# A change to a kernel

A Trainium2 kernel in Tile for eight cores. Each change is traced through the code before it is run; then its result is given, and at the end why.

## The inputs

From the reference program:

~~~python
D_MODEL = 2048
BATCH = 1
SEQ = 256
DEPTH = 2
CHUNK = 64
N_MIXERS = 2
N_LAYERS_A = (DEPTH + 1) // 2
N_LAYERS_B = DEPTH // 2
FOX_HEADS = 16
FOX_HEAD_DIM = D_MODEL // FOX_HEADS
FOX_QKV = FOX_HEADS * FOX_HEAD_DIM
FOX_IN = 3 * FOX_QKV + FOX_HEADS
FOX_Q_BLOCK = 128
FOX_FORGET_BIAS = 3.0
SWA_Q_HEADS = 32
SWA_KV_HEADS = 4
SWA_HEAD_DIM = D_MODEL // SWA_Q_HEADS
SWA_Q = SWA_Q_HEADS * SWA_HEAD_DIM
SWA_KV = SWA_KV_HEADS * SWA_HEAD_DIM
SWA_IN = SWA_Q + 2 * SWA_KV
SWA_WINDOW = 128
SWA_WIN_CHUNKS = SWA_WINDOW // CHUNK
ROPE_THETA = 10000.0
D_FF = 11 * D_MODEL // 4
CONV_WIDTH = 3
EPS = 1e-6
kernel_name = "fox_swa_sink_convglu_hybrid"
_drawn_inputs = setup_float32
def setup_float32(seed: int = 0) -> dict:
    key = jax.random.key(0)
    ks = jax.random.split(key, 17)
    def normal(k, shape, scale):
        return jax.random.normal(k, shape, jnp.float32) * scale
    out_scale = (2 * DEPTH) ** -0.5
    return {
        "x": normal(ks[0], (BATCH, SEQ, D_MODEL), 1.0),
        "attn_norm": 1.0 + normal(ks[1], (DEPTH, D_MODEL), 0.1),
        "ffn_norm": 1.0 + normal(ks[2], (DEPTH, D_MODEL), 0.1),
        "fox_w_in": normal(ks[3], (N_LAYERS_A, D_MODEL, FOX_IN), D_MODEL ** -0.5),
        "fox_f_bias": FOX_FORGET_BIAS + normal(ks[4], (N_LAYERS_A, FOX_HEADS), 0.5),
        "fox_q_norm": 1.0 + normal(ks[5], (N_LAYERS_A, FOX_HEAD_DIM), 0.1),
        "fox_k_norm": 1.0 + normal(ks[6], (N_LAYERS_A, FOX_HEAD_DIM), 0.1),
        "fox_w_out": normal(ks[7], (N_LAYERS_A, FOX_QKV, D_MODEL), FOX_QKV ** -0.5 * out_scale),
        "swa_w_in": normal(ks[8], (N_LAYERS_B, D_MODEL, SWA_IN), D_MODEL ** -0.5),
        "swa_q_norm": 1.0 + normal(ks[9], (N_LAYERS_B, SWA_HEAD_DIM), 0.1),
        "swa_k_norm": 1.0 + normal(ks[10], (N_LAYERS_B, SWA_HEAD_DIM), 0.1),
        "swa_sinks": normal(ks[11], (N_LAYERS_B, SWA_Q_HEADS), 0.5),
        "swa_w_out": normal(ks[12], (N_LAYERS_B, SWA_Q, D_MODEL), SWA_Q ** -0.5 * out_scale),
        "ffn_w_up": normal(ks[13], (DEPTH, D_MODEL, 2 * D_FF), D_MODEL ** -0.5),
        "ffn_conv_w": normal(ks[14], (DEPTH, CONV_WIDTH, D_FF), CONV_WIDTH ** -0.5),
        "ffn_conv_b": normal(ks[15], (DEPTH, D_FF), 0.02),
        "ffn_w_down": normal(ks[16], (DEPTH, D_FF, D_MODEL), D_FF ** -0.5 * out_scale),
    }
def setup_float32(seed=0):
    import zlib
    import numpy as np
    out = dict(_drawn_inputs(seed))
    spreads = {}
    factors = {'fox_q_norm': 3.259,
     'fox_k_norm': 3.726,
     'swa_q_norm': 7.133,
     'swa_k_norm': 7.045,
     'swa_sinks': 8.0,
     'ffn_conv_b': 6.973}
    for name, (base, spread) in spreads.items():
        noise = np.random.default_rng([zlib.crc32(name.encode()), seed]).standard_normal(out[name].shape)
        drawn = base * np.exp(spread * noise) if base else spread * noise
        out[name] = __import__('jax').numpy.asarray(drawn.astype(out[name].dtype))
    for name, factor in factors.items():
        out[name] = (out[name] * factor).astype(out[name].dtype)
    return out
def setup_inputs():
    return {k: jnp.asarray(v).astype(jnp.bfloat16) for k, v in setup_float32(0).items()}
~~~

## The kernel

This version passes the check below. Parts that the changes do not touch are left out, as marked.

~~~python
import numpy as np
import ml_dtypes
from concourse import mybir, bass
BF = mybir.dt.bfloat16
F16 = mybir.dt.float16
F32 = mybir.dt.float32
ACT = mybir.ActivationFunctionType
ALU = mybir.AluOpType
AX = mybir.AxisListType
EPS = 1e-6
D = 2048
NEG = -1e30
# ... lines 13 to 21 left out
def _consts():
    bf = ml_dtypes.bfloat16
    ident = np.eye(128, dtype=np.float32)
# ... lines 25 to 34 left out
    cb = np.concatenate([ident, trineg, negones, causal, swa_a, swa_b], axis=1).astype(bf)
# ... lines 36 to 42 left out
def kernel(tc, ins, outs):
# ... lines 44 to 46 left out
    cb_d = nc.inline_tensor(cb_np, name="cbf")
    cf_d = nc.inline_tensor(cf_np, name="cf32")
    groups = [list(range(8))]
    pid = nc.sync.partition_id()
    pidg = nc.gpsimd.partition_id()
    with (
        tc.sbuf_pool(name="w", bufs=1) as wp,
        tc.sbuf_pool(name="b", bufs=1) as bp,
        tc.sbuf_pool(name="t", bufs=2) as tp,
        tc.psum_pool(name="mm", bufs=5) as mmp,
        tc.psum_pool(name="sm", bufs=3) as smp,
    ):
        def scoped(label):
# ... lines 60 to 69 stand in the diff
            return smp.tile(shape, dt, name=name, tag="sm")
        o_dst = [bp.tile([128, 8, 256], BF, name=f"odst{h}") for h in range(2)]
        x_dst = [bp.tile([128, 8, 256], BF, name=f"xdst{h}") for h in range(2)]
        ag = [[bp.tile([128, 8, 256], BF, name=f"ag{h}{p}") for p in range(3)] for h in range(2)]
        s_dst = [bp.tile([128, 8, 1], F32, name=f"sdst{i}") for i in range(6)]
        shared = [t[:] for t in o_dst + x_dst + ag[0] + ag[1] + s_dst]
        cb = bp.tile([128, 896], BF, name="cb")
        ident16 = bp.tile([128, 128], F16, name="ident16")
        cf = bp.tile([128, 128], F32, name="cf")
        ident = cb[:, 0:128]
        trineg2 = cb[:, 128:384]
        trineg = cb[:, 128:256]
        causal = cb[:, 384:512]
# ... lines 83 to 89 stand in the diff
        sinkb = bp.tile([128, 4], BF, name="sinkb")
        gb = bp.tile([128, 2, 64], BF, name="gb")
        xown = bp.tile([128, 2, 256], BF, name="xown", tag="xtok0")
        ctab = bp.tile([128, 256], F32, name="ctab", tag="xtok1")
        wchain = []
        def wdma(o, i, gate=True):
            d = nc.sync.dma_start(out=o, in_=i)
            if gate and len(wchain) >= 2:
                tc.add_manual_dep(
                    d.ins, wchain[-2].ins.name,
                    mybir.DependencyInfo(mybir.DependencyClass.Sync, mybir.DependencyReason.DATA),
# ... lines 101 to 116 stand in the diff
            g.dma_start(out=xown[:], in_=ins["x"][0, :, bass.ds(pidg * 256, 256)].rearrange("(h p) f -> p h f", p=128))
            g.dma_start(out=cf[:], in_=cf_d[:, 0:128])
            g.dma_start(out=sinkb[:], in_=ins["swa_sinks"][0, bass.ds(pidg * 4, 4)].partition_broadcast(128))
            g.dma_start(out=gb[:, 0, :], in_=ins["swa_q_norm"][0, :].partition_broadcast(128))
            g.dma_start(out=gb[:, 1, :], in_=ins["swa_k_norm"][0, :].partition_broadcast(128))
            g.dma_start(out=ctab[:], in_=cf_d[:, 128:384])
        wfox = wp.tile([128, 16, 770], BF, name="wfox", tag="r1")
        fw = ins["fox_w_in"]
        for c in range(2):
            ks = slice(c * 8, c * 8 + 8)
# ... lines 127 to 133 stand in the diff
        wu = [[None] * 3 for _ in range(2)]
        wd = [None, None]
        def load_up(l):
            t0 = wp.tile([128, 16, 512], BF, name=f"wua{l}")
            t1 = wp.tile([128, 16, 512], BF, name="wub", tag="wub")
            t2 = wp.tile([128, 16, 448], BF, name="wuc", tag="wuc")
            def ld(t, o, col, n):
                for kk in range(2):
                    wdma(t[:, kk * 8:kk * 8 + 8, o:o + n], ins["ffn_w_up"][l, kk * 1024:(kk + 1) * 1024, bass.ds(pid * 704 + col, n)].rearrange("(k p) f -> p k f", p=128))
            ld(t0, 0, 0, 256)
# ... lines 144 to 151 stand in the diff
            for c, (j, ch) in enumerate(((0, 0), (1, 8), (2, 16), (3, 28), (4, 36))):
                wdma(wd[l][:, ch:ch + 8, :], src[j * 128:(j + 1) * 128])
                if j == 2:
                    s4 = src[640:704].rearrange("q (a b) f -> q a b f", b=2)
                    for b in range(2):
                        wdma(wd[l][64 * b:64 * b + 64, 24:28, :], s4[:, :, b, :])
        gconv = bp.tile([128, 6, 258], BF, name="gconv")
        nc.vector.memset(gconv[:, :, 0:2], 0.0)
        nc.vector.tensor_copy(ident16[:], ident)
        ones = bp.tile([128, 1], BF, name="ones")
        nc.vector.memset(ones[:], 1.0)
        mhalf = bp.tile([128, 8], F32, name="mhalf")
        nc.vector.memset(mhalf[:], -0.5)
        kz = [bp.tile([128, 2, 128], F16, name=f"kz{h}") for h in range(2)]
        vz = [bp.tile([128, 2, 128], BF, name=f"vz{h}") for h in range(2)]
        for h in range(2):
# ... lines 168 to 178 stand in the diff
            for t in range(6):
                n = 128 if t < 5 else 64
                nc.tensor.transpose(ps[0:n, t, :], crow[:, t * 128:t * 128 + n], ident[0:8, 0:8])
            nc.vector.tensor_copy(cprm[:, 0:5, :], ps[:, 0:5, :])
            nc.vector.tensor_copy(cprm[0:64, 5, :], ps[0:64, 5, :])
        def cw(l, j, t):
            return cprm[:, t, l * 3 + j:l * 3 + j + 1]
        def cbias(l, t):
            return cprm[:, t, 6 + l:7 + l]
        xT = wp.tile([128, 16, 256], F16, name="xT", tag="r3")
        @scoped('prep_x')
        def prep_x(h):
            hs = slice(h * 128, h * 128 + 128)
            xn = ag[h][1][:].rearrange("p r f -> p (r f)").bitcast(F16)
            ss = tp.tile([128, 1], F32, name="ssx")
            nc.scalar.activation(xn, xraw[h], ACT.Square, scale=float(D) ** -0.5, accum_out=ss[:])
            vx = tp.tile([128, 1], F32, name="vx0")
# ... lines 196 to 215 stand in the diff
            for h in range(2):
                for m in range(2):
                    nc.tensor.transpose(ps[:, m, h * 128:h * 128 + 128], xown[:, h, m * 128:m * 128 + 128], ident)
            nc.vector.tensor_copy(xres[:], ps[:])
        kT = bp.tile([128, 2, 256], F16, name="kT")
# ... lines 221 to 236 stand in the diff
            nk = 128 * (h + 1)
            ssq = tp.tile([128, 4], F32, name="ssq")
            junk = tp.tile([128, 128], BF, name="junkq")
            for i in range(4):
                nc.scalar.activation(junk[:], pq[:, i * 128:(i + 1) * 128], ACT.Square, accum_out=ssq[:, i:i + 1])
            vq = tp.tile([128, 4], F32, name="vq")
# ... lines 243 to 266 stand in the diff
            S = sm([128, 2, nk], name="S")
            for i in range(2):
                nc.tensor.matmul(S[:, i, :], lhsT=qT[:, i, :], rhs=kT[:, i, 0:nk], start=True, stop=False)
                for p in range(2):
                    if h == 1:
# ... lines 272 to 277 stand in the diff
            den = tp.tile([128, 2], F32, name="den")
            for i in range(2):
                nc.scalar.activation(P[:, i, :], S[:, i, :], ACT.Exp, bias=nm[:, i:i + 1], accum_out=den[:, i:i + 1])
            rden = tp.tile([128, 2], F32, name="rden")
            nc.vector.reciprocal(rden[:], den[:])
            for i in range(2):
                nc.vector.tensor_scalar(P[:, i, :], P[:, i, :], rden[:, i:i + 1], None, ALU.mult)
            nt = h + 1
            pp = sm([128, 2, nt, 128], F16, name="pp")
# ... lines 287 to 298 stand in the diff
        kzT = bp.tile([128, 2, 256], F16, name="kzT")
        T1 = [bp.tile([128, 5, 64], F16, name=f"T1{h}") for h in range(2)]
        T2 = [bp.tile([128, 5, 64], F16, name=f"T2{h}") for h in range(2)]
        def prep_swa():
            nc.vector.tensor_scalar(nsink[:], sinkb[:], -1.0, None, ALU.mult)
            nc.vector.tensor_scalar(gb[:, 0, :], gb[:, 0, :], 0.125, None, ALU.mult)
            for h in range(2):
                for T, c in ((T1, 0), (T2, 1)):
                    tab = ctab[:, (h * 2 + c) * 64:(h * 2 + c + 1) * 64]
                    nc.vector.tensor_tensor(T[h][:, 0:4, :], tab.unsqueeze(1).to_broadcast([128, 4, 64]), gb[:, 0, :].unsqueeze(1).to_broadcast([128, 4, 64]), ALU.mult)
                    nc.vector.tensor_tensor(T[h][:, 4, :], tab, gb[:, 1, :], ALU.mult)
        @scoped('swa_in')
        def swa_in(h, w):
            ps = mm([128, 384], name="psw")
            xd = x_dst[h][:].rearrange("p r f -> p (r f)")
# ... lines 314 to 319 stand in the diff
            nk = 128 * (h + 1)
            nt = h + 1
            sq = tp.tile([128, 320], BF, name="sq", tag="sq", bufs=1)
            nc.scalar.activation(sq[:], ps[:, 0:320], ACT.Square)
            ssq = tp.tile([128, 5], F32, name="ssq5")
            nc.vector.tensor_reduce(ssq[:], sq[:].rearrange("p (a b) -> p a b", b=64), AX.X, ALU.add)
            evx = tp.tile([128, 1], F32, name="evx")
            nc.vector.tensor_scalar(evx[:], vx, EPS, None, ALU.mult)
            vq = tp.tile([128, 5], F32, name="vq5")
            nc.vector.tensor_scalar(vq[:], ssq[:], 1.0 / 64, evx[:], ALU.mult, ALU.add)
# ... lines 330 to 334 left out
            m1 = tp.tile([128, 5, 64], F32, name="m1", tag="m1", bufs=1)
            m2 = tp.tile([128, 5, 64], F32, name="m2", tag="m2", bufs=1)
            nc.vector.tensor_tensor(m1[:], p3, T1[h][:], ALU.mult)
            nc.vector.tensor_tensor(m2[:], p3, T2[h][:], ALU.mult)
            qr = tp.tile([128, 5, 64], F16, name="qr", tag="qr", bufs=1)
            nc.vector.tensor_tensor(qr[:, :, 0:32], m1[:, :, 0:32], m2[:, :, 32:64], ALU.subtract)
            nc.vector.tensor_tensor(qr[:, :, 32:64], m1[:, :, 32:64], m2[:, :, 0:32], ALU.add)
            for i in range(2):
                nc.vector.tensor_scalar(kz[h][:, i, i * 64:i * 64 + 64], qr[:, 4, :], rq[:, 4:5], None, ALU.mult)
            pt = sm([128, 4, 128], F16, name="pts")
# ... lines 345 to 353 stand in the diff
                S = sm([128, 2, nk], name="Ssw")
                for i in range(2):
                    nc.tensor.matmul(S[:, i, :], lhsT=qT[:, pr, :], rhs=kzT[:, i, 0:nk], start=True, stop=False)
# ... lines 357 to 362 stand in the diff
            es = tp.tile([128, 4], F32, name="es")
            nc.vector.tensor_tensor(es[:], nm[:], nsink[:], ALU.subtract)
            nc.scalar.activation(es[:], es[:], ACT.Exp)
            P = tp.tile([128, 4, nk], F16, name="Psw", tag="P", bufs=1)
            den = tp.tile([128, 4], F32, name="den4")
            for i in range(4):
                nc.scalar.activation(P[:, i, :], Ss[i // 2][:, i % 2, :], ACT.Exp, bias=nm[:, i:i + 1], scale=rq[:, i:i + 1], accum_out=den[:, i:i + 1])
            nc.vector.tensor_tensor(den[:], den[:], es[:], ALU.add)
            rden = tp.tile([128, 4], F32, name="rden4")
            nc.vector.reciprocal(rden[:], den[:])
            for i in range(4):
                nc.vector.tensor_scalar(P[:, i, :], P[:, i, :], rden[:, i:i + 1], None, ALU.mult)
            pp = sm([128, 4, nt, 128], F16, name="pps")
# ... lines 376 to 381 stand in the diff
            po = sm([128, 2, 128], name="pos")
            for pr in range(2):
                n = 0
                for i in range(2):
# ... lines 386 to 391 stand in the diff
        @scoped('out_proj')
        def out_proj(h, w):
            hs = slice(h * 128, h * 128 + 128)
            ps = mm([128, 2, 128], name="pso")
            od = o_dst[h][:].rearrange("p r f -> p (r f)")
            for m in range(2):
# ... lines 398 to 416 stand in the diff
            rx = tp.tile([128, 1], F32, name="rx")
            nc.gpsimd.tensor_tensor(rx[:], vx[:], mhalf[:, 0:1], ALU.pow)
            return vx, rx
        @scoped('bcast_r')
        def bcast_r(rx):
# ... lines 422 to 464 stand in the diff
                for i in range(4 if half else 8):
                    yield p, (2 * i if half else i), q * 128, c0 + i
# ... lines 467 to 490 stand in the diff
            xtok[h] = bp.tile([128, 256], F32, name=f"xtok{h}", tag=f"xtok{h}")
            ps = sm([128, 2, 128], name="pxt")
# ... lines 493 to 498 stand in the diff
                s = sems.pop()
                n = cc.remote_dma_broadcast_einops(dst[:], src, remote_sem=s, repeat="R p f -> S p R f")
# ... lines 501 to 572 stand in the diff
~~~

## The check

Each version is built for the chip and then run in the instruction-level simulator with its race detector on. The run must end, and the outputs must be finite and agree with the reference within bounds. A version can fail by a data race, a semaphore race, a deadlock, NaN or inf, wrong values, a read of memory that it has not written, or a refusal by the build. The simulator fills memory that was never written with NaN and refuses most reads of bytes that still belong to an earlier tile. Tile gives a tile its slot at its first write; tiles of one tag take their slots in the order in which the code first writes them, while other ready work may be reordered; a deadlock over slots is found when the kernel is built.

## Change 1, to the kernel above

~~~diff
--- before.py
+++ after.py
@@ -60,10 +60,34 @@
             def deco(f):
                 def g(*a):
                     t = "".join(str(v) for v in a if isinstance(v, int))
-                    with nc.named_scope(f"{label}_{t}"):
-                        return f(*a)
+                    it = f(*a)
+                    while True:
+                        with nc.named_scope(f"{label}_{t}"):
+                            try:
+                                v = next(it)
+                            except StopIteration as e:
+                                return e.value
+                        yield v
                 return g
             return deco
+        def run(it):
+            while True:
+                try:
+                    next(it)
+                except StopIteration as e:
+                    return e.value
+        def weave(main, side):
+            done = [False, False]
+            val = [None, None]
+            while not all(done):
+                for i, it in enumerate((main, side)):
+                    if not done[i]:
+                        try:
+                            next(it)
+                        except StopIteration as e:
+                            done[i] = True
+                            val[i] = e.value
+            return val
         def mm(shape, dt=F32, name="mmt"):
             return mmp.tile(shape, dt, name=name, tag="mm")
         def sm(shape, dt=F32, name="smt"):
@@ -83,7 +107,7 @@
         swam = [cb[:, 512:640], cb[:, 640:896]]
         identf = cf[:, 0:128]
         xraw = [ag[h][0][:].rearrange("p r f -> p (r f)") for h in range(2)]
-        rows = bp.tile([26, 128], BF, name="rows")
+        rows = bp.tile([16, 128], BF, name="rows")
         crow = bp.tile([8, 704], BF, name="crow")
         fb = bp.tile([128, 2], BF, name="fb")
         nsink = bp.tile([128, 4], F32, name="nsink")
@@ -101,16 +125,18 @@
                     reason="pace",
                 )
             wchain.append(d)
+        g = nc.gpsimd
+        nc.scalar.dma_start(out=cb[:, 0:128], in_=cb_d[:, 0:128])
         nc.sync.dma_start(out=xraw[0], in_=ins["x"][0, 0:128, :])
-        nc.scalar.dma_start(out=cb[:], in_=cb_d[:, :])
+        nc.scalar.dma_start(out=rows[0:16, :], in_=ins["attn_norm"][0, :].rearrange("(a b) -> a b", b=128))
         nc.sync.dma_start(out=xraw[1], in_=ins["x"][0, 128:256, :])
-        g = nc.gpsimd
-        g.dma_start(out=rows[0:16, :], in_=ins["attn_norm"][0, :].rearrange("(a b) -> a b", b=128))
-        g.dma_start(out=rows[24:25, :], in_=ins["fox_q_norm"][0:1, :])
-        g.dma_start(out=rows[25:26, :], in_=ins["fox_k_norm"][0:1, :])
+        orow = bp.tile([10, 128], BF, name="orow")
         for i, nm in enumerate(("attn_norm", "ffn_norm")):
-            g.dma_start(out=rows[16 + 4 * i:20 + 4 * i, :], in_=ins[nm][:, bass.ds(pidg * 256, 256)].rearrange("l (a b) -> l a b", b=128))
+            g.dma_start(out=orow[4 * i:4 * i + 4, :], in_=ins[nm][:, bass.ds(pidg * 256, 256)].rearrange("l (a b) -> l a b", b=128))
+        g.dma_start(out=orow[8:9, :], in_=ins["fox_q_norm"][0:1, :])
+        g.dma_start(out=orow[9:10, :], in_=ins["fox_k_norm"][0:1, :])
         g.dma_start(out=fb[:], in_=ins["fox_f_bias"][0, bass.ds(pidg * 2, 2)].partition_broadcast(128))
+        g.dma_start(out=cb[:, 128:896], in_=cb_d[:, 128:896])
         def late_loads():
             g.dma_start(out=crow[0:6, :], in_=ins["ffn_conv_w"].rearrange("l j f -> (l j) f"))
             g.dma_start(out=crow[6:8, :], in_=ins["ffn_conv_b"][:, :])
@@ -127,7 +153,7 @@
             rs = slice(c * 1024, (c + 1) * 1024)
             for q in range(3):
                 wdma(wfox[:, ks, q * 256:(q + 1) * 256], fw[0, rs, bass.ds(pid * 256 + q * 2048, 256)].rearrange("(k p) f -> p k f", p=128), gate=False)
-            if c == 1:
+            if c == 0:
                 nc.sync.dma_start(out=wfox[:, :, 768:770], in_=fw[0, :, bass.ds(pid * 2 + 6144, 2)].rearrange("(k p) f -> p k f", p=128), allow_slow_non_contiguous=True)
         wo = [wp.tile([128, 16, 256], BF, name=f"wo{l}", tag="r2") for l in range(1)]
         wdma(wo[0][:], ins["fox_w_out"][0].rearrange("(k p) f -> p k f", p=128))
@@ -144,8 +170,9 @@
             ld(t0, 256, 5632, 256)
             ld(t1, 0, 256, 448)
             ld(t2, 0, 5632 + 256, 448)
-            nc.vector.tensor_copy(t1[:, :, 448:512], t2[:, :, 384:448])
             wu[l] = [t0, t1, t2]
+        def half_tile(l):
+            nc.vector.tensor_copy(wu[l][1][:, :, 448:512], wu[l][2][:, :, 384:448])
         def load_down(l):
             wd[l] = wp.tile([128, 44, 256], BF, name=f"wd{l}", **({"tag": "r1"} if l else {}))
             src = ins["ffn_w_down"][l].rearrange("(r q) f -> q r f", q=704)
@@ -168,11 +195,16 @@
             nc.vector.memset(kz[h][:], 0.0)
             nc.vector.memset(vz[h][:], 0.0)
         prm = bp.tile([128, 26], F32, name="prm")
-        prm_ps = sm([128, 26], BF, name="prmps")
-        nc.tensor.transpose(prm_ps[:], rows[:, :], ident[0:26, 0:26])
-        nc.vector.tensor_copy(prm[:], prm_ps[:])
         gqk = bp.tile([128, 1], F32, name="gqk")
-        nc.vector.scalar_tensor_tensor(gqk[:], prm[:, 24:25], 128.0 ** -0.5, prm[:, 25:26], ALU.mult, ALU.mult)
+        def prep_attn_norm():
+            prm_ps = sm([128, 16], BF, name="prmps")
+            nc.tensor.transpose(prm_ps[:], rows[:, :], ident[0:16, 0:16])
+            nc.vector.tensor_copy(prm[:, 0:16], prm_ps[:])
+        def prep_own_norm():
+            ps = sm([128, 10], BF, name="prmps2")
+            nc.tensor.transpose(ps[:], orow[:, :], ident[0:10, 0:10])
+            nc.vector.tensor_copy(prm[:, 16:26], ps[:])
+            nc.vector.scalar_tensor_tensor(gqk[:], prm[:, 24:25], 128.0 ** -0.5, prm[:, 25:26], ALU.mult, ALU.mult)
         cprm = bp.tile([128, 6, 8], F32, name="cprm")
         def prep_conv():
             ps = sm([128, 6, 8], BF, name="cprmps")
@@ -196,20 +228,20 @@
             nc.vector.tensor_scalar(vx[:], ss[:], EPS, None, ALU.add)
             rx = tp.tile([128, 1], F32, name="rx0")
             nc.gpsimd.tensor_tensor(rx[:], vx[:], mhalf[:, 0:1], ALU.pow)
+            yield
+            pss = []
             for b in range(2):
                 nc.vector.tensor_scalar(xn[:, b * 1024:(b + 1) * 1024], xraw[h][:, b * 1024:(b + 1) * 1024], rx[:], None, ALU.mult)
                 ps = mm([128, 8, 128], F16, name="xtp")
                 for k in range(8):
                     kk = b * 8 + k
                     nc.tensor.transpose(ps[:, k, :], xn[:, kk * 128:(kk + 1) * 128], ident16[:])
-                if b == 0:
-                    nc.vector.tensor_tensor(xT[:, b * 8:b * 8 + 8, hs], ps[:], prm[:, b * 8:b * 8 + 8].unsqueeze(2).to_broadcast([128, 8, 128]), ALU.mult)
-                else:
-                    for k in range(8):
-                        nc.scalar.activation(xT[:, 8 + k, hs], ps[:, k, :], ACT.Copy, scale=prm[:, 8 + k:9 + k])
-        prep_x(0)
-        prep_x(1)
-        late_loads()
+                pss.append(ps)
+            if h == 0:
+                prep_attn_norm()
+            nc.vector.tensor_tensor(xT[:, 0:8, hs], pss[0][:], prm[:, 0:8].unsqueeze(2).to_broadcast([128, 8, 128]), ALU.mult)
+            for k in range(8):
+                nc.scalar.activation(xT[:, 8 + k, hs], pss[1][:, k, :], ACT.Copy, scale=prm[:, 8 + k:9 + k])
         xres = bp.tile([128, 2, 256], F32, name="xres")
         def prep_res():
             ps = sm([128, 2, 256], BF, name="xrp")
@@ -221,16 +253,36 @@
         vfox = [bp.tile([128, 256], BF, name=f"vfox{h}") for h in range(2)]
         fhl = [bp.tile([128, 2, 2], BF, name=f"fhl{h}") for h in range(2)]
         @scoped('fox_in')
-        def fox_in():
-            pq = [mm([128, 512], name="pq") for _ in range(2)]
-            pv = [mm([128, 258], name="pv") for _ in range(2)]
-            for c in range(2):
-                for h in range(2):
-                    hs = slice(h * 128, h * 128 + 128)
-                    for k in range(c * 8, c * 8 + 8):
-                        nc.tensor.matmul(pq[h][:], lhsT=xT[:, k, hs], rhs=wfox[:, k, 0:512], start=(k == 0), stop=(k == 15))
-                        nc.tensor.matmul(pv[h][:], lhsT=xT[:, k, hs], rhs=wfox[:, k, 512:770], start=(k == 0), stop=(k == 15))
+        def fox_in(h):
+            pq = mm([128, 512], name="pq")
+            pv = mm([128, 256], name="pv")
+            hs = slice(h * 128, h * 128 + 128)
+            for k in range(16):
+                nc.tensor.matmul(pq[:], lhsT=xT[:, k, hs], rhs=wfox[:, k, 0:512], start=(k == 0), stop=(k == 15))
+                nc.tensor.matmul(pv[:], lhsT=xT[:, k, hs], rhs=wfox[:, k, 512:768], start=(k == 0), stop=(k == 15))
+                if k % 4 == 3 and k < 15:
+                    yield
             return pq, pv
+        @scoped('fox_gate')
+        def fox_gate():
+            pf = sm([128, 2, 2], name="pf")
+            for h in range(2):
+                for k in range(16):
+                    nc.tensor.matmul(pf[:, h, :], lhsT=xT[:, k, h * 128:h * 128 + 128], rhs=wfox[:, k, 768:770], start=(k == 0), stop=(k == 15))
+            z = tp.tile([128, 2, 2], F32, name="z")
+            nc.vector.tensor_tensor(z[:], pf[:], fb[:].unsqueeze(1).to_broadcast([128, 2, 2]), ALU.add)
+            az = tp.tile([128, 2, 2], F32, name="az")
+            nc.scalar.activation(az[:], z[:], ACT.Abs)
+            ez = tp.tile([128, 2, 2], F32, name="ez")
+            nc.scalar.activation(ez[:], az[:], ACT.Exp, scale=-1.0)
+            lz = tp.tile([128, 2, 2], F32, name="lz")
+            nc.scalar.activation(lz[:], ez[:], ACT.Ln, bias=1.0)
+            yield
+            lf = tp.tile([128, 2, 2], F32, name="lf")
+            nc.vector.scalar_tensor_tensor(lf[:], z[:], 0.0, lz[:], ALU.min, ALU.subtract)
+            for h in range(2):
+                nc.vector.tensor_copy(fhl[h][:, 0, :], lf[:, h, :])
+                nc.vector.tensor_tensor(fhl[h][:, 1, :], lf[:, h, :], fhl[h][:, 0, :], ALU.subtract)
         @scoped('fox_attn')
         def fox_attn(h, pq, pv):
             hs = slice(h * 128, h * 128 + 128)
@@ -243,24 +295,13 @@
             nc.vector.tensor_scalar(vq[:], ssq[:], 1.0 / 128, EPS, ALU.mult, ALU.add)
             rq = tp.tile([128, 4], F32, name="rq")
             nc.gpsimd.tensor_tensor(rq[:], vq[:], mhalf[:, 0:4], ALU.pow)
-            z = tp.tile([128, 2], F32, name="z")
-            nc.vector.tensor_tensor(z[:], pv[:, 256:258], fb[:], ALU.add)
-            az = tp.tile([128, 2], F32, name="az")
-            nc.scalar.activation(az[:], z[:], ACT.Abs)
-            ez = tp.tile([128, 2], F32, name="ez")
-            nc.scalar.activation(ez[:], az[:], ACT.Exp, scale=-1.0)
-            lz = tp.tile([128, 2], F32, name="lz")
-            nc.scalar.activation(lz[:], ez[:], ACT.Ln, bias=1.0)
-            lf = tp.tile([128, 2], F32, name="lf")
-            nc.vector.scalar_tensor_tensor(lf[:], z[:], 0.0, lz[:], ALU.min, ALU.subtract)
-            nc.vector.tensor_copy(fhl[h][:, 0, :], lf[:])
-            nc.vector.tensor_tensor(fhl[h][:, 1, :], lf[:], fhl[h][:, 0, :], ALU.subtract)
             nc.scalar.activation(vfox[h][:], pv[:, 0:256], ACT.Copy)
             qkn = tp.tile([128, 4, 128], F16, name="qkn", tag="m1", bufs=1)
             nc.vector.tensor_tensor(qkn[:], pq[:].rearrange("p (a b) -> p a b", b=128), rq[:].unsqueeze(2).to_broadcast([128, 4, 128]), ALU.mult)
             pt = sm([128, 4, 128], F16, name="pt")
             for i in range(4):
                 nc.tensor.transpose(pt[:, i, :], qkn[:, i, :], ident16[:])
+            yield
             qT = tp.tile([128, 2, 128], F16, name="qT")
             nc.vector.tensor_scalar(qT[:], pt[:, 0:2, :], gqk[:], None, ALU.mult)
             nc.scalar.activation(kT[:, :, hs], pt[:, 2:4, :], ACT.Copy)
@@ -272,6 +313,7 @@
                         nc.tensor.matmul(S[:, i, :], lhsT=fhl[0][:, p, i:i + 1].to_broadcast([128, 128]), rhs=trineg2, start=False, stop=False)
                     nc.tensor.matmul(S[:, i, nk - 128:nk], lhsT=fhl[h][:, p, i:i + 1].to_broadcast([128, 128]), rhs=trineg, start=False, stop=False)
                 nc.tensor.matmul(S[:, i, nk - 128:nk], lhsT=ident, rhs=causal, start=False, stop=True)
+            yield
             nm = tp.tile([128, 2], F32, name="nm")
             nc.vector.tensor_reduce(nm[:], S[:], AX.X, ALU.max, negate=True)
             P = tp.tile([128, 2, nk], F16, name="P", tag="P", bufs=1)
@@ -287,12 +329,14 @@
             for i in range(2):
                 for t in range(nt):
                     nc.tensor.transpose(pp[:, i, t, :], P[:, i, t * 128:(t + 1) * 128], ident16[:])
+            yield
             PT = tp.tile([128, 2, nt, 128], F16, name="PT", tag="PT", bufs=1)
             nc.vector.tensor_copy(PT[:], pp[:])
             po = sm([128, 2, 128], name="po")
             for i in range(2):
                 for t in range(nt):
                     nc.tensor.matmul(po[:, i, :], lhsT=vfox[t][:, i * 128:(i + 1) * 128], rhs=PT[:, i, t, :], start=(t == 0), stop=(t == nt - 1))
+            yield
             osend = tp.tile([128, 256], BF, name="osend")
             nc.vector.tensor_copy(osend[:], po[:].rearrange("p a b -> p (a b)"))
             return osend
@@ -314,6 +358,7 @@
             for k in range(16):
                 nc.tensor.matmul(ps[:], lhsT=xd[:, k * 128:(k + 1) * 128], rhs=w[:, k, :], start=(k == 0), stop=(k == 15))
             return ps
+            yield
         @scoped('swa_attn')
         def swa_attn(h, ps, vx, rx):
             hs = slice(h * 128, h * 128 + 128)
@@ -345,9 +390,11 @@
             for i in range(2):
                 nc.tensor.transpose(pt[:, i, :], qr[:, 2 * i:2 * i + 2, :].rearrange("p a b -> p (a b)"), ident16[:])
                 nc.tensor.transpose(pt[:, 2 + i, :], kz[h][:, i, :], ident16[:])
+            yield
             qT = tp.tile([128, 2, 128], F16, name="qTs", tag="qT")
             nc.vector.tensor_copy(qT[:], pt[:, 0:2, :])
             nc.scalar.activation(kzT[:, :, hs], pt[:, 2:4, :], ACT.Copy)
+            yield
             mx = tp.tile([128, 4], F32, name="mx")
             Ss = []
             for pr in range(2):
@@ -357,6 +404,7 @@
                     nc.tensor.matmul(S[:, i, :], lhsT=ident, rhs=swam[h], start=False, stop=True)
                 nc.vector.tensor_reduce(mx[:, 2 * pr:2 * pr + 2], S[:], AX.X, ALU.max)
                 Ss.append(S)
+            yield
             nm = tp.tile([128, 4], F32, name="nm4")
             nc.vector.scalar_tensor_tensor(nm[:], mx[:], -1.0, rq[:, 0:4], ALU.mult, ALU.mult)
             nc.vector.tensor_tensor(nm[:], nm[:], nsink[:], ALU.min)
@@ -376,6 +424,7 @@
             for i in range(4):
                 for t in range(nt):
                     nc.tensor.transpose(pp[:, i, t, :], P[:, i, t * 128:(t + 1) * 128], ident16[:])
+            yield
             PT = tp.tile([128, 4, nt, 128], F16, name="PTs", tag="PT", bufs=1)
             nc.vector.tensor_copy(PT[:, 0:2], pp[:, 0:2])
             nc.scalar.activation(PT[:, 2:4], pp[:, 2:4], ACT.Copy)
@@ -386,6 +435,7 @@
                     for t in range(nt):
                         nc.tensor.matmul(po[:, pr, :], lhsT=vz[t][:, i, :], rhs=PT[:, 2 * pr + i, t, :], start=(n == 0), stop=(n == 2 * nt - 1))
                         n += 1
+            yield
             osend = tp.tile([128, 256], BF, name="osend")
             nc.vector.tensor_copy(osend[:], po[:].rearrange("p a b -> p (a b)"))
             return osend
@@ -398,19 +448,22 @@
                 for k in range(16):
                     nc.tensor.matmul(ps[:, m, :], lhsT=w[:, k, m * 128:(m + 1) * 128], rhs=od[:, k * 128:(k + 1) * 128], start=(k == 0), stop=(k == 15))
             nc.vector.tensor_tensor(xres[:, :, hs], xres[:, :, hs], ps[:], ALU.add)
-        @scoped('make_msg')
-        def make_msg(h, gc):
+            yield
+        @scoped('send_x')
+        def send_x(h, gc, i):
             hs = slice(h * 128, h * 128 + 128)
             msg = tp.tile([128, 2, 128], BF, name="msg")
             nc.vector.tensor_tensor(msg[:], xres[:, :, hs], prm[:, gc:gc + 2].unsqueeze(2).to_broadcast([128, 2, 128]), ALU.mult)
             sq = tp.tile([128, 2, 128], BF, name="sqm")
             nc.scalar.activation(sq[:], xres[:, :, hs], ACT.Square, scale=float(D) ** -0.5)
+            gather(x_dst[h], flat(msg))
+            yield
             ps = sm([128, 1], name="pss")
             for m in range(2):
                 nc.tensor.matmul(ps[:], lhsT=sq[:, m, :], rhs=ones[:], start=(m == 0), stop=(m == 1))
             ssm = tp.tile([128, 1], F32, name="ssm")
             nc.vector.tensor_scalar(ssm[:], ps[:], EPS / 8, None, ALU.add)
-            return msg, ssm
+            gather(s_dst[i], ssm[:])
         def recv_stat(i):
             vx = tp.tile([128, 1], F32, name="vx")
             nc.vector.tensor_reduce(vx[:], s_dst[i][:].rearrange("p r f -> p (r f)"), AX.X, ALU.add)
@@ -422,43 +475,63 @@
             ps = sm([128, 128], name="prb")
             nc.tensor.matmul(ps[:], lhsT=rx[:].to_broadcast([128, 128]), rhs=identf, start=True, stop=True)
             rb = tp.tile([128, 128], F32, name="rb")
-            rbh = tp.tile([128, 128], F32, name="rbh")
             nc.scalar.activation(rb[:], ps[:], ACT.Copy)
-            nc.scalar.activation(rbh[:], ps[:], ACT.Copy, scale=0.5)
-            return rb, rbh
-        @scoped('up_mm')
-        def up_mm(l, h, j):
+            return rb
+            yield
+        @scoped('up')
+        def up(l, h, i):
+            JS = (0, 1, 2, 5, 3, 4)
             xd = x_dst[h][:].rearrange("p r f -> p (r f)")
-            ps = mm([128, 2, 128], name="psu")
-            for q in range(2 if j < 5 else 1):
-                if j < 2:
-                    w, o = wu[l][0], q * 256 + j * 128
+            s = h * 128
+            prev = [None]
+            act = None
+            def tail():
+                if prev[0] is None:
+                    return
+                j, n, th, y, u, dst, ps = prev[0]
+                prev[0] = None
+                z = tp.tile([128, 128], BF, name="zz")
+                nc.vector.scalar_tensor_tensor(z[0:n, :], th[0:n, :], 1.0, y[0:n, :], ALU.add, ALU.mult)
+                nc.vector.tensor_tensor(dst[0:n, 0, :], z[0:n, :], u[0:n, :], ALU.mult)
+                if j == 5:
+                    nc.vector.tensor_copy(dst[64:128, 0, :], dst[0:64, 0, :])
+            for idx, j in enumerate(JS):
+                if j == 5 and h == 0:
+                    half_tile(l)
+                ps = mm([128, 2, 128], name="psu")
+                for q in range(2 if j < 5 else 1):
+                    if j < 2:
+                        w, o = wu[l][0], q * 256 + j * 128
+                    else:
+                        w, o = wu[l][1 + q], (j - 2) * 128
+                    for k in range(16):
+                        nc.tensor.matmul(ps[:, q, :], lhsT=w[:, k, o:o + 128], rhs=xd[:, k * 128:(k + 1) * 128], start=(k == 0), stop=(k == 15))
+                if idx == 0:
+                    vx, rx = recv_stat(i)
+                    rb = run(bcast_r(rx))
+                yield
+                if idx % 2 == 0:
+                    act = tp.tile([128, 2, 128], BF, name="actsend")
+                n = 128 if j < 5 else 64
+                nc.vector.tensor_tensor(gconv[0:n, j, 2 + s:130 + s], ps[0:n, 0, :], rb[0:n, :], ALU.mult)
+                y = tp.tile([128, 128], BF, name="y", bufs=3)
+                nc.scalar.activation(y[0:n, :], gconv[0:n, j, 2 + s:130 + s], ACT.Identity, scale=cw(l, 2, j)[0:n], bias=cbias(l, j)[0:n])
+                u = tp.tile([128, 128], BF, name="u", bufs=3)
+                if j < 5:
+                    nc.vector.scalar_tensor_tensor(u[:], ps[:, 1, :], 0.5, rb[:], ALU.mult, ALU.mult)
                 else:
-                    w, o = wu[l][1 + q], (j - 2) * 128
-                for k in range(16):
-                    nc.tensor.matmul(ps[:, q, :], lhsT=w[:, k, o:o + 128], rhs=xd[:, k * 128:(k + 1) * 128], start=(k == 0), stop=(k == 15))
-            return ps
-        @scoped('up_post')
-        def up_post(l, h, j, ps, rb, rbh, dst):
-            n = 128 if j < 5 else 64
-            s = h * 128
-            nc.vector.tensor_tensor(gconv[0:n, j, 2 + s:130 + s], ps[0:n, 0, :], rb[0:n, :], ALU.mult)
-            y = tp.tile([128, 128], BF, name="y", bufs=3)
-            nc.scalar.activation(y[0:n, :], gconv[0:n, j, 2 + s:130 + s], ACT.Identity, scale=cw(l, 2, j)[0:n], bias=cbias(l, j)[0:n])
-            nc.vector.scalar_tensor_tensor(y[0:n, :], gconv[0:n, j, 1 + s:129 + s], cw(l, 1, j)[0:n], y[0:n, :], ALU.mult, ALU.add)
-            nc.vector.scalar_tensor_tensor(y[0:n, :], gconv[0:n, j, s:128 + s], cw(l, 0, j)[0:n], y[0:n, :], ALU.mult, ALU.add)
-            th = tp.tile([128, 128], BF, name="th")
-            nc.scalar.activation(th[0:n, :], y[0:n, :], ACT.Tanh, scale=0.5)
-            u = tp.tile([128, 128], BF, name="u")
-            if j < 5:
-                nc.vector.tensor_tensor(u[:], ps[:, 1, :], rbh[:], ALU.mult)
-            else:
-                nc.vector.tensor_tensor(u[0:64, :], ps[64:128, 0, :], rbh[64:128, :], ALU.mult)
-            z = tp.tile([128, 128], BF, name="zz")
-            nc.vector.scalar_tensor_tensor(z[0:n, :], th[0:n, :], 1.0, y[0:n, :], ALU.add, ALU.mult)
-            nc.vector.tensor_tensor(dst[0:n, :], z[0:n, :], u[0:n, :], ALU.mult)
-            if j == 5:
-                nc.vector.tensor_copy(dst[64:128, :], dst[0:64, :])
+                    nc.vector.scalar_tensor_tensor(u[0:64, :], ps[64:128, 0, :], 0.5, rb[64:128, :], ALU.mult, ALU.mult)
+                tail()
+                if idx % 2 == 0 and idx:
+                    gather(ag[h][idx // 2 - 1], flat(pact))
+                nc.vector.scalar_tensor_tensor(y[0:n, :], gconv[0:n, j, 1 + s:129 + s], cw(l, 1, j)[0:n], y[0:n, :], ALU.mult, ALU.add)
+                nc.vector.scalar_tensor_tensor(y[0:n, :], gconv[0:n, j, s:128 + s], cw(l, 0, j)[0:n], y[0:n, :], ALU.mult, ALU.add)
+                th = tp.tile([128, 128], BF, name="th")
+                nc.scalar.activation(th[0:n, :], y[0:n, :], ACT.Tanh, scale=0.5)
+                prev[0] = (j, n, th, y, u, act[:, idx % 2:idx % 2 + 1, :], ps)
+                pact = act
+            tail()
+            gather(ag[h][2], flat(pact))
         DCH = [(0, 0, 0, 0), (0, 1, 8, 0), (1, 0, 16, 0), (1, 1, 24, 1), (2, 0, 28, 0), (2, 1, 36, 0)]
         def dchunks():
             for p, q, c0, half in DCH:
@@ -467,24 +540,31 @@
         @scoped('pack')
         def pack(h):
             t = ag[h][1][64:128].rearrange("p (a b) f -> p a b f", b=2)
+            yield
             nc.vector.tensor_copy(t[:, :, 0, 128:256], t[:, :, 1, 128:256])
         @scoped('down0')
         def down0(h):
             hs = slice(h * 128, h * 128 + 128)
             ps = [sm([128, 128], name="psd") for _ in range(2)]
+            run(pack(h))
             for n, (p, r, o, c) in enumerate(dchunks()):
                 for m in range(2):
                     nc.tensor.matmul(ps[m][:], lhsT=wd[0][:, c, m * 128:(m + 1) * 128], rhs=ag[h][p][:, r, o:o + 128], start=(n == 0), stop=(n == 43))
+                if n in (11, 23, 35):
+                    yield
             for m in range(2):
                 nc.vector.tensor_tensor(xres[:, m, hs], xres[:, m, hs], ps[m][:], ALU.add)
         @scoped('down1')
         def down1(h):
             ps = mm([128, 256], name="psd1")
+            run(pack(h))
             for n, (p, r, o, c) in enumerate(dchunks()):
                 nc.tensor.matmul(ps[:], lhsT=ag[h][p][:, r, o:o + 128], rhs=wd[1][:, c, :], start=(n == 0), stop=(n == 43))
             y = tp.tile([128, 256], BF, name="yout")
             nc.vector.tensor_tensor(y[:], ps[:], xtok[h][:], ALU.add)
-            return y
+            gather(x_dst[h], y[:])
+            yield
+            yield
         xtok = [None, None]
         @scoped('make_xtok')
         def make_xtok(h):
@@ -493,6 +573,7 @@
             for m in range(2):
                 nc.tensor.transpose(ps[:, m, :], xres[:, m, h * 128:h * 128 + 128], identf)
             nc.vector.tensor_copy(xtok[h][:], ps[:].rearrange("p a b -> p (a b)"))
+            yield
         with tc.collective(replica_groups=groups, shared_outs=shared, sems=30) as cc:
             sems = list(cc.sems)
             def gather(dst, src):
@@ -501,72 +582,103 @@
                 cc.wait_inc(s, n, acquire=[dst[:]])
             def flat(t):
                 return t[:].rearrange("p a b -> p (a b)")
-            def send_x(h, gc, i):
-                msg, ssm = make_msg(h, gc)
-                gather(x_dst[h], flat(msg))
-                gather(s_dst[i], ssm[:])
-            def ffn(l, h, rr):
-                rb, rbh = bcast_r(rr)
-                for p, js in enumerate(((0, 1), (2, 5), (3, 4))):
-                    act = tp.tile([128, 256], BF, name="actsend")
-                    for q, j in enumerate(js):
-                        ps = up_mm(l, h, j)
-                        up_post(l, h, j, ps, rb, rbh, act[:, q * 128:(q + 1) * 128])
-                    gather(ag[h][p], act[:])
-                    if p == 1:
-                        pack(h)
-            pq, pv = fox_in()
-            load_up(0)
-            oA = fox_attn(0, pq[0], pv[0])
-            gather(o_dst[0], oA[:])
-            oB = fox_attn(1, pq[1], pv[1])
-            gather(o_dst[1], oB[:])
-            load_down(0)
-            prep_res()
-            prep_conv()
-            out_proj(0, wo[0])
-            send_x(0, 20, 0)
-            out_proj(1, wo[0])
-            send_x(1, 20, 1)
-            wswa = wp.tile([128, 16, 384], BF, name="wswa", tag="r3")
-            sw = ins["swa_w_in"]
-            wdma(wswa[:, :, 0:256], sw[0, :, bass.ds(pid * 256, 256)].rearrange("(k p) f -> p k f", p=128))
-            for q in range(2):
-                wdma(wswa[:, :, 256 + q * 64:320 + q * 64], sw[0, :, bass.ds((pid // 2) * 64 + 2048 + q * 256, 64)].rearrange("(k p) f -> p k f", p=128))
-            vxA, rxA = recv_stat(0)
-            ffn(0, 0, rxA)
-            wo.append(wp.tile([128, 16, 256], BF, name="wo1", tag="r2"))
-            wdma(wo[1][:], ins["swa_w_out"][0].rearrange("(k p) f -> p k f", p=128))
-            load_up(1)
-            load_down(1)
-            prep_swa()
-            down0(0)
-            send_x(0, 18, 2)
-            vxB, rxB = recv_stat(1)
-            ffn(0, 1, rxB)
-            vx, rx = recv_stat(2)
-            ps = swa_in(0, wswa)
-            oA = swa_attn(0, ps, vx[:], rx[:])
-            gather(o_dst[0], oA[:])
-            down0(1)
-            send_x(1, 18, 3)
-            out_proj(0, wo[1])
-            send_x(0, 22, 4)
-            vx, rx = recv_stat(3)
-            ps = swa_in(1, wswa)
-            oB = swa_attn(1, ps, vx[:], rx[:])
-            gather(o_dst[1], oB[:])
-            make_xtok(0)
-            vxA, rxA = recv_stat(4)
-            ffn(1, 0, rxA)
-            out_proj(1, wo[1])
-            send_x(1, 22, 5)
-            make_xtok(1)
-            vxB, rxB = recv_stat(5)
-            yA = down1(0)
-            gather(x_dst[0], yA[:])
-            ffn(1, 1, rxB)
-            nc.sync.dma_start(out=out[0, 0:128, :], in_=x_dst[0][:].rearrange("p r f -> p (r f)"))
-            yB = down1(1)
-            gather(x_dst[1], yB[:])
-            nc.sync.dma_start(out=out[0, 128:256, :], in_=x_dst[1][:].rearrange("p r f -> p (r f)"))
+            def fox_attn_s(h, pq, pv):
+                o = yield from fox_attn(h, pq, pv)
+                gather(o_dst[h], o[:])
+            def swa_attn_s(h, ps, vx, rx):
+                o = yield from swa_attn(h, ps, vx, rx)
+                gather(o_dst[h], o[:])
+            def steps(it, n):
+                for _ in range(n):
+                    try:
+                        next(it)
+                    except StopIteration:
+                        return
+            with tc.manual_schedule():
+                a = prep_x(0)
+                b = prep_x(1)
+                next(a)
+                next(b)
+                run(a)
+                run(b)
+                late_loads()
+                pqA, pvA = run(fox_in(0))
+                prep_own_norm()
+                gt = fox_gate()
+                next(gt)
+                fB = fox_in(1)
+                aA = fox_attn_s(0, pqA, pvA)
+                next(fB)
+                run(gt)
+                next(aA)
+                next(fB)
+                next(aA)
+                next(fB)
+                pqB, pvB = run(fB)
+                next(aA)
+                prep_res()
+                prep_conv()
+                run(aA)
+                load_up(0)
+                load_down(0)
+                aB = fox_attn_s(1, pqB, pvB)
+                next(aB)
+                next(aB)
+                run(out_proj(0, wo[0]))
+                xA = send_x(0, 20, 0)
+                next(xA)
+                next(aB)
+                run(aB)
+                run(xA)
+                uA = up(0, 0, 0)
+                steps(uA, 2)
+                run(out_proj(1, wo[0]))
+                xB = send_x(1, 20, 1)
+                next(xB)
+                next(uA)
+                run(xB)
+                wswa = wp.tile([128, 16, 384], BF, name="wswa", tag="r3")
+                sw = ins["swa_w_in"]
+                wdma(wswa[:, :, 0:256], sw[0, :, bass.ds(pid * 256, 256)].rearrange("(k p) f -> p k f", p=128))
+                for q in range(2):
+                    wdma(wswa[:, :, 256 + q * 64:320 + q * 64], sw[0, :, bass.ds((pid // 2) * 64 + 2048 + q * 256, 64)].rearrange("(k p) f -> p k f", p=128))
+                prep_swa()
+                run(uA)
+                wo.append(wp.tile([128, 16, 256], BF, name="wo1", tag="r2"))
+                wdma(wo[1][:], ins["swa_w_out"][0].rearrange("(k p) f -> p k f", p=128))
+                uB = up(0, 1, 1)
+                steps(uB, 2)
+                run(down0(0))
+                xA = send_x(0, 18, 2)
+                next(xA)
+                next(uB)
+                run(xA)
+                run(uB)
+                load_up(1)
+                load_down(1)
+                vx, rx = recv_stat(2)
+                ps = run(swa_in(0, wswa))
+                aA = swa_attn_s(0, ps, vx[:], rx[:])
+                weave(down0(1), aA)
+                xB = send_x(1, 18, 3)
+                run(xB)
+                vx, rx = recv_stat(3)
+                run(out_proj(0, wo[1]))
+                xA = send_x(0, 22, 4)
+                next(xA)
+                ps = run(swa_in(1, wswa))
+                run(xA)
+                run(make_xtok(0))
+                aB = swa_attn_s(1, ps, vx[:], rx[:])
+                uA = up(1, 0, 4)
+                weave(uA, aB)
+                run(out_proj(1, wo[1]))
+                xB = send_x(1, 22, 5)
+                run(xB)
+                run(make_xtok(1))
+                uB = up(1, 1, 5)
+                run(uB)
+                run(down1(0))
+                nc.sync.dma_start(out=out[0, 0:128, :], in_=x_dst[0][:].rearrange("p r f -> p (r f)"))
+                run(down1(1))
+                nc.sync.dma_start(out=out[0, 128:256, :], in_=x_dst[1][:].rearrange("p r f -> p (r f)"))
~~~

### Trace

1. The diff, hunk by hunk.
 - `scoped` becomes a generator wrapper; `run` and `weave` are new.
 - `rows` shrinks to 16 partitions; `orow` [10,128] is new; the loads of `cb`, `rows` and `orow` are split over queues.
 - The forget-gate columns 768:770 load at `c == 0`; the `t1` copy moves to `half_tile`.
 - `prm` is filled by `prep_attn_norm` and `prep_own_norm`, one `sm` tile each; `prep_x` gets a yield.
 - `fox_in(h)` is per half; `fox_gate` uses one `sm` tile, `pf`.
 - `fox_attn` and `swa_attn` get yields; `send_x` absorbs `make_msg`; `rbh` goes.
 - `up` replaces `up_mm`/`up_post`; `down0` yields at n = 11, 23, 35; `down1` gathers its own result.
 - The main sequence is rewritten under `tc.manual_schedule()`, with `weave(down0(1), aA)` and `weave(uA, aB)`.

2. Generator plumbing. Do functions that only return still work? `swa_in` has `return ps` followed by an unreachable `yield`, so it is a generator and `run` hands back `e.value`. `fox_in` yields at k = 3, 7, 11; the main code does three `next(fB)` and then `run(fB)`, which returns `(pq, pv)`. `fox_attn` yields four times (pt, S, pp, po); the three `next(aA)` and `run(aA)` fit. Closed.

3. The parameter columns. `prm[:, 0:16]` comes from `rows`, written in `prep_attn_norm` inside the first resumed `prep_x(0)`, ahead of its first read by the `xT` multiply. Columns 16:26 come from `orow` rows 0-3 (attn own), 4-7 (ffn own), 8 and 9 (q, k). The old layout was 16+4i and 24, 25, so `prm[:, 24:25]`, `gc` = 18, 20 and 22 keep their meaning. `ident[0:10, 0:10]` lies in the `cb[:, 0:128]` that loads first. `gqk` is written in `prep_own_norm`, before `next(aA)` uses it. Closed.

4. The fox gate. `pf[:, 0, :]` and `pf[:, 1, :]` share a bank. Could the second group's start destroy the first? By the Trainium skill's PSUM page, `first_mm` clears bits and not data, and group 0 has finished its 16 matmuls before group 1 starts, so its sums remain. `fhl` is written by `run(gt)` ahead of the S matmuls that read it. Closed.

5. `up`. Trip idx 0: `act` is new, `rb` is made, j = 0, `tail` does nothing, `prev` is set. Trip idx 2 (j = 2): a second `act` is made, `tail()` writes j = 1 into the old `act` through the stored `dst`, then `gather(ag[h][0], flat(pact))` sends the old one. Trip idx 3 is j = 5, and `half_tile` runs first when h is 0, so columns 448:512 of `t1` exist before `o = 384` reads 384:512. Last: `tail()` and `gather(ag[h][2])`. `y` and `u` have 3 buffers, `th` 2; only one previous set is held. The multiply by 0.5 and `rb` equals the old `rbh` product, with a single PSUM input. Closed.

6. Weight slots. `load_up(1)` reuses `wub` and `wuc` after `run(uB)`; `wo1` takes `r2` after `out_proj(1, wo[0])`; `wswa` takes `r3` after the last `xT` read; `wd[1]` takes `r1` after `wfox` is finished. Each new first write follows the old readers in code order. Closed.

7. `sm` slots in the first part; the pool has `bufs=3`. Writing order: prmps, prmps2, pf, pt, S, pp, xrp, cprmps, po. `pp` stays live over xrp and cprmps, which makes three; xrp is read by `xres` at once, and `PT` reads `pp` before `po` is written. For `aB`, S is live while `out_proj` uses only `mm`; then pp, po, pss and prb follow, never above three. Closed.

8. `sm` slots in `weave(down0(1), aA)`. Does the interleaving ever need four? `down0` makes `ps = [sm([128, 128], name="psd") for _ in range(2)]`, both first written at n = 0 (m = 0 and 1), both read only by the `xres` add after n = 43. The chunk table gives 8+8+8+4+8+8 = 44 trips.
 - Round 1: `down0` to n = 11, psd0 and psd1 live (2). `swa_attn` writes `pt` (3) and yields.
 - Round 2: `down0` to n = 23. `swa_attn` reads `pt` into `qT` and `kzT`, freeing it (2), and yields.
 - Round 3: `down0` to n = 35, still both live. `swa_attn` runs `for pr`: the first `S = sm([128, 2, nk], name="Ssw")` takes the third slot (3). The second S needs a fourth.
 - The first S is kept in `Ss` and read by `nc.scalar.activation(P[:, i, :], Ss[i // 2]...)`, which stands after the next yield, in round 4, and needs `nm`, hence `mx` of both S tiles. It cannot free itself.
 - psd0 and psd1 are freed only by the adds in round 4, behind matmuls n = 36 to 43, which stand after the second S's matmuls in the code.

9. Does something let the n = 36..43 matmuls go first? Both are TensorE work. The Trainium skill's TensorE page says matmuls start and complete in program order. The sequence is inside `with tc.manual_schedule():`, which by its name keeps the written order. In that order the second S's first matmul waits for a slot that only a later matmul on the same engine can release: a cycle. If the scheduler still reordered ready work, the remaining `down0` matmuls could go ahead and free the slots; the printed code does not show that it does.

10. Second weave. `up` uses `mm` tiles plus one short-lived `prb`, so `aB`'s two S tiles and `pps` fit in three. `vx` and `rx` have two buffers: `recv_stat(3)` and `recv_stat(4)` hold one each, and `aB` reads its own in its first step. Closed.

11. Remote buffers. `send_x(0, 22, 4)` overwrites `x_dst[0]` after `out_proj(0)`, which needs every core's `o_dst[0]`, sent after that core's `swa_in(0)`. `down1(0)` into `x_dst[0]` needs every core's `ag[0]`, sent after its `up(1, 0)` matmuls. Closed.

12. Weighing. One fault remains: four live `sm` tiles over three slots in round 3 of the first weave, the freeing work behind the waiter on the same engine. It does not depend on timing if the written order holds, and would be found when the kernel is built. The forecast is a deadlock over slots.

Verdict before the run: it deadlocks (chance of passing: 11 in 100).

### Result

The version deadlocked.

~~~text
concourse.bass_interp.DeadlockException: Deadlock detected!
Tile Ssw_1519 (needed by I-1520, InstMatmult from kernel.py::403) is waiting for a slot of tag 'sm' of pool 'sm' (bufs=3); all of that tag's slots are held by Ssw_1513, psd_1401, psd_1402.
If the tiles on a line above must be live at the same time, raise bufs= for their tag or give some of them another tag.
Core 0, ins I-1521, InstMatmult from kernel.py::404 deadlocked waiting for instruction I-1520, InstMatmult from kernel.py::403 to start in instruction I-1521
Core 0, ins I-1522, InstMatmult from kernel.py::403 deadlocked waiting for instruction I-1521, InstMatmult from kernel.py::404 to start in instruction I-1522
Core 0, ins I-1523, InstMatmult from kernel.py::404 deadlocked waiting for instruction I-1521, InstMatmult from kernel.py::404 to start in instruction I-1523
Core 0, ins I-1523, InstMatmult from kernel.py::404 deadlocked waiting for instruction I-1522, InstMatmult from kernel.py::403 to start in instruction I-1523
Core 0, ins I-1524, InstTensorReduce from kernel.py::405 deadlocked waiting for instruction I-1521, InstMatmult from kernel.py::404 to complete in instruction I-1524
Core 0, ins I-1524, InstTensorReduce from kernel.py::405 deadlocked waiting for instruction I-1523, InstMatmult from kernel.py::404 to complete in instruction I-1524
Core 0, ins I-1526, InstMatmult from kernel.py::552 deadlocked waiting for instruction I-1523, InstMatmult from kernel.py::404 to start in instruction I-1526
Core 0, ins I-1527, InstMatmult from kernel.py::552 deadlocked waiting for instruction I-1526, InstMatmult from kernel.py::552 to start in instruction I-1527
Core 0, ins I-1528, InstMatmult from kernel.py::552 deadlocked waiting for instruction I-1527, InstMatmult from kernel.py::552 to start in instruction I-1528
Core 0, ins I-1528, InstMatmult from kernel.py::552 deadlocked waiting for instruction I-1526, InstMatmult from 
~~~

## Trying a fix

Step 8 already found this fault. `Ssw_1519` is the second S tile; `Ssw_1513` is the first, and `psd_1401` and `psd_1402` are the pair of `down0(1)`. The cut message's I-1526 is a `down0` matmul queued behind. The pair needs slots outside `sm`, and `mm` has them free.

~~~diff
--- before.py
+++ after.py
@@ -546,5 +546,5 @@
         def down0(h):
             hs = slice(h * 128, h * 128 + 128)
-            ps = [sm([128, 128], name="psd") for _ in range(2)]
+            ps = [mm([128, 128], name="psd") for _ in range(2)]
             run(pack(h))
             for n, (p, r, o, c) in enumerate(dchunks()):
~~~

In the first weave `sm` then carries only `swa_attn`'s tiles, at most three live. `mm` has five slots: there it holds `psw` and the pair, three; in `down0(0)` the open `uB` holds one `psu`, also three. A [128, 128] F32 tile fits the bank and PSUM does not grow. The remaining risk is a fault behind the deadlock, in the rewritten sequence or the left-out lines. Chance of passing: 82 in 100.

The patched version passed the check.

The pass confirms that `psd` in `mm` removes the cycle for the check, with five `mm` slots enough; the patched version was not run on a chip. The patch cures the fault: the weave stays whole and no order is added. It gives up two `mm` slots while `down0` runs. Another place to mend is the main sequence, where `down0(1)` could end before `aA` starts its S tiles, at the cost of that interleaving.

## Why change 1 failed

A slot is freed only when its tile's last use is done, so under a kept order, where no other slot of the tag can come free, neither that use nor the work it needs may depend, through data or an engine's queue, on the write that waits for the slot. Here the adds that would free the `psd` pair need `down0` matmuls that are queued behind the second S's matmul, and the message lists the pair and the first S as the holders of the three slots. In the first kernel `swa_attn(0, ...)` was written in full before `down0(1)`, so the code did not interleave their `sm` tiles.

On a chip. The build stops while the instructions are being ordered, so no program exists and nothing reaches a chip.

The trace in hindsight. Step 8 decided the case: its count of four live `sm` tiles over three slots in round 3 holds.

Step 9 left open whether the remaining `down0` matmuls could be moved ahead, and read `manual_schedule` "by its name". The message settles that: I-1526 is queued behind I-1523 in the chain from I-1520, so they were not moved ahead.

The trace named no second fault, and the patched version showed none. The counts of steps 7 and 10 are consistent with its pass.

To carry over. When generators are interleaved under a fixed schedule, count the live tiles of each tag at every first write of one, also between two yields, and check that nothing that must run to free a slot waits, through data or its engine's queue, for the write that needs the slot.
